# A change to a kernel

A Trainium2 kernel in raw Bass. Each change is traced through the code before it is run; then its result is given, and at the end why.

## The inputs

From the reference program:

~~~python
D_MODEL = 1024
BATCH = 1
SEQ = 128
DEPTH = 2
DEC_BATCH = 1
DEC_SEQ = 256
PAST_LEN = 128
GRID_W = 64
N_EVEN = (DEPTH + 1) // 2
N_ODD = DEPTH // 2
N_MOD = 6
EPS = 1e-6
SSD_HEADDIM = 64
SSD_HEADS = D_MODEL // SSD_HEADDIM
D_SSD = SSD_HEADS * SSD_HEADDIM
SSD_GROUPS = 4
SSD_STATE = 128
SSD_CHUNK = 128
CONV_W = 5
CONV_CH = D_SSD + 2 * SSD_GROUPS * SSD_STATE
D_SGU = D_MODEL
SGU_GROUPS = 4
SGU_GDIM = D_SGU // SGU_GROUPS
SGU_CHUNK = 128
IN_COLS = D_SSD + CONV_CH + 2 * SSD_HEADS + 2 * D_SGU
MLA_HEADS = 8
Q_RANK = 384
KV_RANK = 256
QK_NOPE = 128
QK_ROPE = 64
V_HEAD = 128
QK_DIM = QK_NOPE + QK_ROPE
ROPE_AXIS = QK_ROPE // 2
ROPE_THETA = 10000.0
Q_BLOCK = 128
D_FF = 2816
N_EXPERTS = 8
TOP_K = 2
MOE_BLOCK = 128
kernel_name = 'hybrid_ssd_sgu_mla_dit_step'
~~~

The reference program's inputs, by name, type and shape:

~~~text
x_prompt: float32 [1, 128, 1024]
x_sample: float32 [1, 256, 1024]
c: float32 [1, 1024]
state_ssm: float32 [1, 1, 2, 16, 64, 128]
cache_ckv: float32 [1, 1, 128, 256]
cache_kpe: float32 [1, 1, 128, 64]
c_ctx: float32 [1024]
w_mod: float32 [2, 1024, 6144]
b_mod: float32 [2, 6144]
w_in: float32 [1, 1024, 5152]
conv_w: float32 [1, 5, 2048]
conv_b: float32 [1, 2048]
dt_bias: float32 [1, 2, 16]
a_log: float32 [1, 2, 16]
d_skip: float32 [1, 16]
ssd_norm: float32 [1, 1024]
sgu_norm: float32 [1, 1024]
w_sp: float32 [1, 4, 128, 128]
b_sp: float32 [1, 4, 128]
w_out: float32 [1, 2048, 1024]
ffn_w_gate: float32 [1, 1024, 2816]
ffn_w_up: float32 [1, 1024, 2816]
ffn_w_down: float32 [1, 2816, 1024]
w_dq: float32 [1, 1024, 384]
q_a_norm: float32 [1, 384]
w_uq: float32 [1, 384, 1536]
w_dkv: float32 [1, 1024, 320]
kv_a_norm: float32 [1, 256]
w_ukv: float32 [1, 256, 2048]
q_norm: float32 [1, 192]
k_norm: float32 [1, 192]
w_o: float32 [1, 1024, 1024]
router: float32 [1, 1024, 8]
moe_w_gate: float32 [1, 8, 1024, 2816]
moe_w_up: float32 [1, 8, 1024, 2816]
moe_w_down: float32 [1, 8, 2816, 1024]
~~~

## The kernel

This version passes the check below. Parts that the changes do not touch are left out, as marked.

~~~python
from contextlib import ExitStack
import numpy as np
import concourse.bass as bass
from concourse import mybir
F32 = mybir.dt.float32
I32 = mybir.dt.int32
U32 = mybir.dt.uint32
ACT = mybir.ActivationFunctionType
ALU = mybir.AluOpType
AXX = mybir.AxisListType.X
P = 128
D = 1024
KT = D // P
NT = 3
TOK = NT * P
LAT = 2 * P
EPS = 1e-6
NMOD = 6 * KT
HEADS, HD, GROUPS, STATE = 16, 64, 4, 128
# ... lines 20 to 37 left out
BANKS = 8
# ... lines 39 to 41 left out
NPIECE = 3
MRING = 11
MSLOT = 2048
HC = 5
# ... lines 46 to 72 left out
def hybrid_trunk(nc, x_prompt, x_sample, c, state_ssm, cache_ckv, cache_kpe, c_ctx, w_mod, b_mod,
# ... lines 74 to 78 left out
    with ctx:
# ... lines 80 to 85 left out
        HTXN = sb("HTXN", [P, 2 * KT * TOK])
        HT = HTXN[:, 0:KT * TOK].rearrange("p (k t) -> p k t", k=KT)
# ... lines 88 to 91 left out
        beyond, before = CST[:, 4 * P:5 * P], CST[:, 5 * P:6 * P]
# ... lines 93 to 100 left out
        modT = sb("modT", [P, 2, NMOD, 2])
        GB = sb("GB", [P, 2, D])
# ... lines 103 to 106 left out
        bmodc = colT[:, 0, 16:112].rearrange("p (l m) -> p l m", l=2)
# ... lines 108 to 113 left out
        mrow = arena[:, keep_at:keep_at + 1024].rearrange("p (b n) -> p b n", b=2)
        wspT = arena[:, keep_at + 1024:keep_at + 1536].rearrange("p (g t) -> p g t", g=SGRP)
        wdt = arena[:, keep_at + 1536:keep_at + 1792].rearrange("p (k n) -> p k n", k=KT)
        svz = arena[:, keep_at + 2512:keep_at + 2512 + 62 * KT].rearrange("p (k n) -> p k n", k=KT)
        dt_lanes = GB[:, 0, 0:TOK]
# ... lines 119 to 121 left out
        def lay(sizes):
            out, at = [], 0
# ... lines 124 to 237 left out
        x_loaded, const_loaded, small_loaded, prow_loaded, wsp_loaded, st_loaded, cache_loaded, iota_loaded = sems(
# ... lines 239 to 243 left out
        xn_ready, x_updated, mod_ready, sv_ready = sems("xn_ready", "x_updated", "mod_ready", "sv_ready")
# ... lines 245 to 249 left out
        y_begun, r_ready, cd_ready, wm_ready, y_ready, yn_ready = sems("y_begun", "r_ready", "cd_ready", "wm_ready", "y_ready", "yn_ready")
# ... lines 251 to 255 left out
        xe_written, y_written = sems("xe_written", "y_written")
# ... lines 257 to 265 stand in the diff
        full_at = [0] * RING
        def chunk(label, *parts):
            s = len(chunks) % RING
            full_at[s] += 16 * len(parts)
            where[label] = (s, full_at[s])
            chunks.append((label, parts))
        def mod_chunk(layer, j):
            chunk(("mod", layer, j), (0, kmaj(w_mod[layer])[:, :, 512 * j:512 * j + 512]))
        def ff_chunks(label, wg, wu, wd):
# ... lines 275 to 281 stand in the diff
        win = kmaj(w_in[0])
        for j in range(4):
# ... lines 284 to 305 stand in the diff
        for j, (n0, w_) in enumerate(WO_COLS):
            chunk(("wo", j), (0, kmaj(w_o[0])[:, :, n0:n0 + w_]))
        assert len(chunks) % RING == 0 and sum(w_ for _, w_ in WO_COLS) == D
        STATIC = len(chunks)
        def part(label, k, n, at=0):
            return ring[:, where[label][0], at:at + k * n].rearrange("p (k n) -> p k n", k=k)
        fills, place, turn = [0] * BANKS, {}, [0]
        def filled(label):
            b, n = place[label]
            return bank_full[b], n
        def drained(label):
            b, n = place[label]
            return bank_free[b], n
# ... lines 319 to 324 left out
        for n, label in enumerate(MOE_FILLS):
            MOE_PER[(n + 6) % BANKS] += 1
            MOE_PLACE[label] = ((n + 6) % BANKS, MOE_PER[(n + 6) % BANKS])
        for label, b in ((("y", 0, 0), 2), (("y", 0, 1), 3), (("y", 1, 0), 0), (("y", 1, 1), 1), (("y", 2, 0), 4), (("y", 2, 1), 5),
                         (("T5", 0), 6), (("T5", 1), 7), (("X", 0, 0), 6), (("X", 0, 1), 7)):
# ... lines 330 to 349 left out
        TILES = [("k", 3), ("k", 0), ("k", 1), ("k", 2), ("q", 0), ("q", 1), ("q", 2)]
        HEAD_TILES = [(h, t) for h in range(MH) for t in range(NT)]
        AHEAD = 3
        TURNS = [(t, g) for t in range(NT) for g in range(GROUPS)]
# ... lines 354 to 367 left out
        def _(pe):
            mm, tp = nc.tensor.matmul, nc.tensor.transpose
            def fill(label, bank=None):
                if bank is None and turn[0] % BANKS == held_bank[0]:
                    turn[0] += 1
                b = turn[0] % BANKS if bank is None else bank
                turn[0] += bank is None
                fills[b] += 1
                place[label] = (b, fills[b])
                if fills[b] > 1:
                    pe.wait_ge(bank_free[b], fills[b] - 1)
                return PSUM[b], bank_full[b]
            def landed(label):
                pe.wait_ge(ring_full[where[label][0]], where[label][1])
            held_bank = [None]
# ... lines 383 to 407 left out
            def mod_rows(layer, j, at=None):
# ... lines 409 to 416 left out
                released[label] = filled(("mr", layer, j))
            def mod_columns(layer, j, at=None):
                pe.wait_ge(*drained(("mr", layer, j)))
                bank, full = fill(("mc", layer, j), at)
                side = MOD_ORDER.index(j) % 2
# ... lines 422 to 436 stand in the diff
                    last = mm(bank[q:q + 32, :], svz[:, k, 30 - 2 * n:62 - 2 * n], w[:, k, :],
                              start=(n == 0 and k < 4), stop=(n == len(group) - 1 and k >= 4))
                if n < len(group) - 1:
# ... lines 440 to 456 stand in the diff
                        for k in range(4):
                            m = which * KT + 4 * half + k
                            last = mm(bank[:, k * P:(k + 1) * P], modT[:, layer, m, s:s + 1].to_broadcast([P, P]), ident, start=True, stop=True)
                        last.then_inc(full, 1)
            def token_major(name, label, lhs, kt, width):
                landed(label)
                w = part(label, kt, width)
                for t in range(NT):
                    bank, full = fill((name, t))
# ... lines 466 to 498 left out
            for j in range(4):
# ... lines 500 to 504 left out
                for m in range(4):
                    bank, full = begun[m] if j == 0 else fill(("xbc", 4 * j + m, "p"))
                    for k in range(4 if j == 0 else 0, KT):
# ... lines 508 to 525 stand in the diff
                last = mm(bank[:, 32 * t:32 * t + 32], dt_lanes[:, t * P:(t + 1) * P], pick, start=True, stop=True)
            last.then_inc(full, 1)
# ... lines 528 to 535 stand in the diff
                for half in range(2):
                    bank, full = fill(("sg", t, half))
# ... lines 538 to 613 left out
                state_output(2 - d, d)
# ... lines 615 to 620 stand in the diff
                for h in range(HPG):
# ... lines 622 to 626 left out
                    w_release[i] = (w_used, i // 2 + 1)
# ... lines 628 to 634 stand in the diff
            landed(("wout", 0))
            w = part(("wout", 0), 16, 256)
            early_out = []
            for t in range(2):
                for half in range(2):
                    pe.wait_ge(*drained(("yu", t, half)))
                bank, full = fill((("wout", 0, "p"), t))
# ... lines 642 to 647 stand in the diff
                    blocks(("yy", t, half), [Y[:, t, (4 * half + k) * P:(4 * half + k + 1) * P] for k in range(4)])
# ... lines 649 to 658 left out
            bank, full = fill((("wout", 0, "p"), 2))
            for k in range(2 * KT):
                last = mm(bank[:, 0:256], YT[:, k, 2 * P:3 * P], w[:, k, :], start=(k == 0), stop=(k == 2 * KT - 1))
            last.then_inc(full, 1)
# ... lines 663 to 669 stand in the diff
                label = ("ffn", "gu", j)
                landed(label)
                for m in range(n):
                    for name, at in (("g", 0), ("u", 2048)):
                        w = part(label, KT, n * P, at)
                        bank, full = fill((name, f0 + m))
                        for k in range(KT):
# ... lines 677 to 684 stand in the diff
                banks = [fill(("down", dp, t)) for t in range(NT)]
                for fh in range(2):
                    label = ("ffn", "dn", dp, fh)
# ... lines 688 to 695 left out
                    if fh == 0:
# ... lines 697 to 708 stand in the diff
                    if i == 0:
                        landed("ukv")
                    pe.wait_ge(*drained(("ckvT", t)))
                    w = part("ukv", 2, 2048)
                    for j in range(4):
                        bank, full = fill(("kv", t, j))
# ... lines 715 to 731 left out
            token_major("dkv_p", "dkv", HT, KT, KVR + ROPE)
            token_major("dq_p", "dq", HT, KT, QR)
# ... lines 734 to 738 left out
                blocks(("qaT", t), [qa[:, t, k * P:(k + 1) * P] for k in range(3)])
# ... lines 740 to 745 stand in the diff
                blocks(("hT", i, 2), [kq_v[:, i % 2, D + k * P:D + (k + 1) * P] for k in range(4)])
            for i in range(len(TILES)):
                for q in range(3):
                    pe.wait_ge(*drained(("hT", i, q)))
            def scores(n):
                h, t = HEAD_TILES[n]
                bank, full = fill(("s", n))
# ... lines 753 to 757 left out
            def values(h):
                for t in range(NT):
                    pe.wait_ge(*drained(("pT", NT * h + t)))
                bank, full = fill(("o", h))
# ... lines 762 to 764 left out
                              start=(k == 0), stop=(k == 2))
# ... lines 766 to 771 stand in the diff
                pe.wait_ge(pr_ready, n + 1)
# ... lines 773 to 778 stand in the diff
            for j, (_, w_) in enumerate(WO_COLS):
                token_major(("wo", j, "p"), ("wo", j), OT, KT, w_)
            gate_rows(1, 5, 3, (0,))
            to_feature_major(3)
            ht_ready(3)
            bank, full = fill("lg_lanes")
            for k in range(KT):
                q = 32 * (k % 4)
                last = mm(bank[q:q + 8, 0:TOK], wrt[:, k, :], HT[:, k, :], start=(k < 4), stop=(k >= 4))
# ... lines 788 to 835 left out
            def act_of(f, i, w):
                j, m = f // 4, f % 4
                at = (j * NPIECE + i) * 512 if j < HC else HC * NPIECE * 512 + i * 256
# ... lines 839 to 934 left out
            def turn_rest(e, pieces):
                for n in range(2):
# ... lines 937 to 941 left out
                    for i in here:
                        pe.wait_ge(*moe_drained(("gu5", i), e))
                        w = pieces[i][1]
                        at = 256 * (i % 2)
# ... lines 946 to 1060 left out
        def _(act):
# ... lines 1062 to 1075 left out
            def evacuate(label, pairs):
                act.wait_ge(*filled(label))
                for out, src in pairs:
                    last = copy(out, src)
                last.then_inc(drained(label)[0], 1)
            def bank_of(label):
                return PSUM[place[label][0]]
            def mod_row(layer, j):
                n = MOD_ORDER.index(j)
# ... lines 1085 to 1094 stand in the diff
                        act.wait_ge(x_updated, NT * (n - 1) + t + 1)
# ... lines 1096 to 1105 left out
            def gates(n, sides=(0, 1)):
                for s in sides:
                    for half in range(2):
                        evacuate(("gb", n, s, half), [(GB[:, s, 512 * half:512 * half + 512], bank_of(("gb", n, s, half))[:, :])])
# ... lines 1110 to 1132 left out
            act.wait_ge(mod_ready, 1)
            modulated(0, 0, 0, (1,), 1)
            for out, src in ((dtb_r, dt_bias.rearrange("a d h -> a (d h)")), (alog_r, a_log.rearrange("a d h -> a (d h)")),
                             (dsk_r, d_skip), (qn_r, q_norm), (kn_r, k_norm), (kvn_r, kv_a_norm), (sgn_r, sgu_norm)):
                act.dma_start(out, src.to_broadcast([P, src.shape[1]])).then_inc(small_loaded, 16)
            for col, norm in enumerate((k_norm, q_norm)):
                act.dma_start(gcol[:, col:col + 1], norm[0, 0:NOPE].rearrange("(p o) -> p o", o=1)).then_inc(small_loaded, 16)
                for half in range(2):
                    act.dma_start(gcol[64 * half:64 * half + 64, 2 + col:3 + col],
                                  norm[0, NOPE:].rearrange("(p o) -> p o", o=1)).then_inc(small_loaded, 16)
            act.dma_start(wdt[:, :, :], win[:, :, 3072:3104]).then_inc(small_loaded, 16)
            act.dma_start(wrt[:, :, :], kmaj(router[0])).then_inc(small_loaded, 16)
            def conv_silu(ct):
                act.wait_ge(conv_done, ct + 1)
                act_fn(CV[:, ct, :], CV[:, ct, :], ACT.Silu).then_inc(cv_ready, 1)
            act.wait_ge(raw_zero, 1)
            for ct in range(CCT):
                if ct >= 4:
                    act.wait_ge(conv_done, ct - 3)
                b = bank_of(("xbc", ct, "p"))
                evacuate(("xbc", ct, "p"), [(raw[:, ct % 4, PAD:PAD + P], b[:, 0:P]),
# ... lines 1154 to 1162 stand in the diff
            act_fn(dtu, dtw, ACT.Exp).then_inc(dt_exp, 1)
            act.wait_ge(small_loaded, 16 * 15)
# ... lines 1165 to 1167 left out
            for j in range(2):
                for t in range(NT):
                    evacuate((("v", j, "p"), t), [(V[:, t, 512 * j:512 * j + 512], bank_of((("v", j, "p"), t))[:, :])])
# ... lines 1171 to 1174 left out
            root("v", NT)
# ... lines 1176 to 1183 stand in the diff
            act.wait_ge(cs_ready, 1)
# ... lines 1185 to 1188 left out
            for d in range(2):
                for half in range(2):
                    evacuate(("st", d, half), [(stT[:, d, 512 * half:512 * half + 512], bank_of(("st", d, half))[:, :])])
# ... lines 1192 to 1202 left out
            def cb_dt(i):
                t, g = TURNS[i]
                if i >= 2:
                    act.wait_ge(wm_ready, i - 1)
# ... lines 1207 to 1214 left out
            for i in range(len(TURNS)):
                act.wait_ge(*filled(("sc", i)))
                if i >= 2:
                    act.wait_ge(*w_release[i - 2])
# ... lines 1219 to 1226 stand in the diff
                    label = ("yu", t, half)
                    evacuate(label, [(YT[:, 8 + 4 * half:12 + 4 * half, t * P:(t + 1) * P], bank_of(label)[:, :].rearrange("p (k t) -> p k t", k=4))])
            for t in range(NT):
# ... lines 1230 to 1235 stand in the diff
                for k in range(4):
                    last = act_fn(YT[:, k, t * P:(t + 1) * P], bank_of(label)[:, k * P:(k + 1) * P], ACT.Copy, scale=ssdn[:, k:k + 1])
# ... lines 1238 to 1255 stand in the diff
            def expanded(i):
                kind, t = TILES[i]
                if i >= 2:
                    act.wait_ge(*filled(("hT", i - 2, 2)))
                for j in range(4):
                    if kind == "k":
                        b = bank_of(("kv", t, j))[:, :].rearrange("p (h n) -> p h n", h=2)
                        evacuate(("kv", t, j), [(KQN[:, i % 2, 2 * j:2 * j + 2, :], b[:, :, 0:NOPE]),
# ... lines 1264 to 1268 left out
                if kind == "k":
# ... lines 1270 to 1273 left out
                    copy(KQR[:, i % 2, :, :], kpe[:, t, :].unsqueeze(1).broadcast_to([P, MH, ROPE])).then_inc(kpe_ready, 1)
# ... lines 1275 to 1315 left out
            act.wait_ge(sq_done, squares[0])
# ... lines 1317 to 1322 stand in the diff
                b = bank_of(("pT", n))
                if t == 0:
                    pair = (PT[:, h % 2, 0:P], b[:, 0:P])
                else:
                    pair = (PT[:, h % 2, P:896].rearrange("p (k q) -> p k q", k=3)[:, :, (t - 1) * P:t * P],
                            b[:, 0:TOK].rearrange("p (k q) -> p k q", k=3))
                evacuate(("pT", n), [pair])
            for n, (h, t) in enumerate(HEAD_TILES):
                kn = P if t == 0 else TOK
# ... lines 1332 to 1336 left out
                if n >= 2:
# ... lines 1338 to 1343 stand in the diff
            modulated(3, 1, 3)
            evacuate("lg_lanes", [(lg_lanes, bank_of("lg_lanes")[:, 0:TOK])])
            for t in range(NT):
                evacuate(("h2", t, 0), [(H2[:, t, 0:512], bank_of(("h2", t, 0))[:, :])])
            evacuate(("ga0", 0), [(xe[:, 0, 0:4, :].rearrange("p k t -> p (k t)"), bank_of(("ga0", 0))[:, :])])
            gates(3, (1,))
# ... lines 1350 to 1359 left out
            for e in range(NE):
# ... lines 1361 to 1365 left out
                for j in range(1, HC):
                    for i in range(NPIECE):
                        gated(j, i, e)
                    for i in range(NPIECE):
                        at = ((j - 1) * NPIECE + i) * 512
# ... lines 1371 to 1374 left out
                for i in range(NPIECE):
                    at = ((HC - 1) * NPIECE + i) * 512
                    moe_evacuate(("T", HC - 1, i), e, act_a[:, at:at + 512], moe_bank_of(("T", HC - 1, i))[:, :])
                at = HC * NPIECE * 512
# ... lines 1379 to 1387 left out
        def _(dve):
# ... lines 1389 to 1398 left out
            def bank_of(label):
                return PSUM[place[label][0]]
# ... lines 1401 to 1412 left out
            def modulated(n, layer, i, tiles=range(NT), half=1):
                for t in tiles:
# ... lines 1415 to 1417 left out
                    for k in range(4 * half, 4 * half + 4):
                        last = v.tensor_scalar(HT[:, k, t * P:(t + 1) * P], bank_of(label)[:, (k % 4) * P:(k % 4 + 1) * P],
                                               modT[:, layer, (i + 1) * KT + k, s:s + 1], modT[:, layer, i * KT + k, s:s + 1], ALU.mult, ALU.add)
                    last.then_inc(drained(label)[0], 1)
            def add_bias(layer, j):
                label = ("mc", layer, j)
# ... lines 1424 to 1444 stand in the diff
                for t in range(NT):
# ... lines 1446 to 1475 left out
            def first_scales(js, half):
                for j in js:
                    add_bias(0, j)
                for j in js:
                    dve.wait_ge(*drained(("mc", 0, j)))
                sc = modT[:, 0, KT + 4 * half:KT + 4 * half + 4, :]
# ... lines 1482 to 1485 left out
            first_scales((1, 3), 1).then_inc(mod_ready, 1)
            dve.wait_ge(mod_ready, 1)
            modulated(0, 0, 0, (0, 2))
            for ct in range(CCT):
                dve.wait_ge(*drained(("xbc", ct, "p")))
# ... lines 1491 to 1498 left out
            dve.wait_ge(small_loaded, 16 * 15)
            dve.wait_ge(*filled("dt"))
            v.tensor_tensor(dtx.rearrange("p (t n) -> p t n", t=NT), bank_of("dt")[:, 0:96].rearrange("p (t n) -> p t n", t=NT),
                            dtb_r.unsqueeze(1).broadcast_to([P, NT, 32]), ALU.add).then_inc(drained("dt")[0], 1)
# ... lines 1503 to 1519 left out
            v.scalar_tensor_tensor(dtA.rearrange("p (t n) -> p t n", t=NT), dtt.rearrange("p (t n) -> p t n", t=NT), -1.0,
                                   aexp.unsqueeze(1).broadcast_to([P, NT, 32]), ALU.mult, ALU.mult).then_inc(dta_ready, 1)
            dve.wait_ge(sq_done, sq_at["v"])
# ... lines 1523 to 1529 stand in the diff
                    dve.wait_ge(*filled(label))
                    dve.wait_ge(*drained((("u", half, "p"), t)))
                    for g in range(2):
                        gg = 2 * half + g
# ... lines 1534 to 1540 stand in the diff
            dve.wait_ge(*filled("cs"))
# ... lines 1542 to 1554 left out
            for t in range(NT):
                dve.wait_ge(*drained(("xs", t, 0)))
                dve.wait_ge(*drained(("xs", t, 1)))
                v.tensor_tensor(Y[:, t, :].rearrange("p (h d) -> p h d", h=HEADS), XS[:, t, :].rearrange("p (h d) -> p h d", h=HEADS),
                                dsk_r.unsqueeze(2).broadcast_to([P, HEADS, HD]), ALU.mult).then_inc(y_begun, 1)
            dve.wait_ge(y_begun, NT)
            def add_state_output(t, d, halves_=(0, 1)):
                for half in halves_:
# ... lines 1563 to 1566 left out
                    v.tensor_tensor(o.rearrange("p (h d) -> p h d", h=8), bank_of(label)[:, :].rearrange("p (h d) -> p h d", h=8),
                                    e8_.unsqueeze(2).broadcast_to([P, 8, HD]), ALU.mult).then_inc(drained(label)[0], 1)
# ... lines 1569 to 1595 left out
            def scan_weights(i):
                dve.wait_ge(*drained(("sc", i)))
                dve.wait_ge(dve_step, cd_step[i])
                v.tensor_tensor(EW[:, i % 2, :], EW[:, i % 2, :], CD[:, i % 2, :], ALU.mult).then_inc(wm_ready, 1)
# ... lines 1600 to 1609 left out
            for i, (t, g) in enumerate(TURNS):
# ... lines 1611 to 1620 left out
                            dve.wait_ge(*drained((("z", j, "p"), tt)))
# ... lines 1622 to 1627 stand in the diff
                v.tensor_scalar(Y[:, t, :], Y[:, t, :], r[:, 0:1], None, ALU.mult).then_inc(yn_ready, 1)
# ... lines 1629 to 1634 left out
            for j in range(4):
                gated_update("wout", j, 256 * j, 256, j == 3, 0)
# ... lines 1637 to 1639 left out
            for f in range(FT):
# ... lines 1641 to 1648 stand in the diff
            normalise(2)
            modulated(2, 1, 0)
            def head_norm(i):
                kind, t = TILES[i]
# ... lines 1653 to 1705 left out
            def head_out(h):
                dve.wait_ge(*filled(("o", h)))
                v.tensor_copy(OT[:, h, :], bank_of(("o", h))[:, 0:TOK]).then_inc(drained(("o", h))[0], 1)
            maximum(0)
            maximum(1)
            for n, (h, t) in enumerate(HEAD_TILES):
                kn = P if t == 0 else TOK
                if n + 2 < len(HEAD_TILES):
                    maximum(n + 2)
                dve.wait_ge(*drained(("s", n)))
# ... lines 1716 to 1721 stand in the diff
            for j, (n0, w_) in enumerate(WO_COLS):
# ... lines 1723 to 1895 left out
        def _(pool):
# ... lines 1897 to 1901 left out
            def dt_a_steps(i):
                t, g = TURNS[i]
                if i >= 2:
                    pool.wait_ge(*filled(("sc", i - 2)))
                a = dtA.rearrange("p (t d h) -> p t d h", t=NT, d=2)[:, t, :, HPG * g:HPG * g + HPG]
                g_.tensor_tensor(steps_of[i % 2].rearrange("p (d h l) -> p d h l", d=2, h=HPG),
                                 CST[:, P:3 * P].rearrange("p (d l) -> p d l", d=2).unsqueeze(2).broadcast_to([P, 2, HPG, P]),
                                 a.unsqueeze(3).broadcast_to([P, 2, HPG, P]), ALU.mult).then_inc(r_ready, 1)
            def x_dt_decay(t, d):
                o = 32 * t + 16 * d
                g_.tensor_tensor(by_head(W[:, d, :]), by_head(XS[:, t, :]), over(den[:, o:o + 16]), ALU.mult).then_inc(xde_ready, 1)
# ... lines 1913 to 1919 stand in the diff
# ... lines 1920 to 1994 left out
        def _(sp):
            def load(n):
                label, parts = chunks[n]
                s = n % RING
                if n >= RING:
                    sp.wait_ge(*released[chunks[n - RING][0]])
                for at, src in parts:
                    k, w = src.shape[1], src.shape[2]
                    sp.dma_start(ring[:, s, at:at + k * w].rearrange("p (k n) -> p k n", k=k), src).then_inc(ring_full[s], 16)
            load(0)
            sp.dma_start(X[:, 0, :], x_prompt[0]).then_inc(x_loaded, 16)
            sp.dma_start(X[:, 1:3, :], x_sample[0].rearrange("(t p) d -> p t d", p=P)).then_inc(x_loaded, 16)
            for n in range(1, RING + 2):
                load(n)
            sp.dma_start(praw[:, 2:6, :], w_sp[0].rearrange("g t s -> t g s")).then_inc(wsp_loaded, 16)
            first_v = [l for l, _ in chunks].index(("v", 0))
            for n in range(RING + 2, first_v):
                load(n)
            sp.wait_ge(*filled("wsp"))
            sp.dma_start(st_raw, state_ssm[0, 0].rearrange("d (i hh) q n -> (hh q) d i n", hh=2)).then_inc(st_loaded, 16)
# ... lines 2015 to 2038 stand in the diff
# ... lines 2039 to 2048 left out
                sp.dma_start(mslot[n % MRING].rearrange("p (k n) -> p k n", k=k), src).then_inc(mslot_full[n % MRING], 16)
            for n in range(RING * SLOT // MSLOT):
                if n % 2 == 0:
# ... lines 2052 to 2057 stand in the diff
            sp.wait_ge(x_updated, 3 * NT)
            sp.dma_start(iota, iota_dram).then_inc(iota_loaded, 16)
            for n in range(MRING, PER):
                sp.wait_ge(moe_used, n - MRING + 1)
                moe_load(n)
            sp.wait_ge(order_ready, 1)
            for p in range(1, NE):
                turn_at.append(sp.value_load(order_i[0:1, p:p + 1], min_val=0, max_val=NE - 1))
            for n in range(PER, NE * PER):
                sp.wait_ge(moe_used, n - MRING + 1)
                moe_load(n)
            for t in range(NT):
                dst = y_prompt[0] if t == 0 else y_sample[0, (t - 1) * P:t * P, :]
                for h in range(2):
                    sp.wait_ge(x_updated, 3 * NT + 2 * NT + 2 * t + h + 1)
                    sp.dma_start(dst[:, 512 * h:512 * h + 512], X[:, t, 512 * h:512 * h + 512]).then_inc(y_out, 16)
            sp.wait_ge(state_out, 32)
            sp.wait_ge(kv_out, 32)
            sp.wait_ge(y_out, 96)
# ... lines 2077 to 2099 left out
~~~

## The check

Each version is built for the chip and then run in the instruction-level simulator with its race detector on. The run must end, and the outputs must be finite and agree with the reference within bounds. A version can fail by a data race, a semaphore race, a deadlock, NaN or inf, wrong values, a read of memory that it has not written, or a refusal by the build. The simulator fills memory that was never written with NaN and refuses most reads of bytes that still belong to an earlier tile.

## Change 1, to the kernel above

~~~diff
--- before.py
+++ after.py
@@ -257,9 +257,12 @@
         early_loaded, late_loaded = sems("early0", "early1", "early2"), sems("late0", "late1", "late2")
         y_filled, y_whole = sems("y_filled", "y_whole")
         xrow_loaded = [sem(f"xrow_loaded{i}") for i in range(NPIECE)]
-        MOD_WITH = {"v": 8, "u": 10}
         MOD_ORDER = [0, 2, 1, 3]
-        MOD_GROUP = [list(range(4, 12)), list(range(12))]
+        MOD_GROUP = {"scan": [(0, j) for j in range(4, 10)],
+                     "ffn": [(0, 10), (0, 11)] + [(1, j) for j in range(5)],
+                     "mla": [(1, j) for j in range(5, 12)]}
+        MOD_READY = {(0, 2): 2, (0, 5): 3, (1, 2): 4, (1, 5): 4}
+        SCAN_MODS = {0: 4, 1: 5, 2: 6, 4: 7, 6: 8, 8: 9}
         def kmaj(w):
             return w.rearrange("(k p) n -> p k n", p=P)
         chunks, where, released = [], {}, {}
@@ -275,7 +278,7 @@
             for j, (f0, n) in enumerate(GU):
                 chunk((label, "gu", j), (0, kmaj(wg)[:, :, P * f0:P * (f0 + n)]),
                       (2048, kmaj(wu)[:, :, P * f0:P * (f0 + n)]))
-                if label == "ffn":
+                if label == "ffn" and j < 5:
                     mod_chunk(1, j)
             for dp, fh in DN:
                 chunk((label, "dn", dp, fh), (0, kmaj(wd)[:, FH * fh:FH * (fh + 1), 256 * dp:256 * dp + 256]))
@@ -284,22 +287,28 @@
             for first in ((0, 2) if j == 0 else ()):
                 mod_chunk(0, first)
             chunk(("xbc", j), (0, win[:, :, D + 512 * j:D + 512 * j + 512]))
-            for behind in ((1, 3), (4,), (5,), (6, 7))[j]:
+            for behind in ((1, 3) if j == 0 else ()):
                 mod_chunk(0, behind)
         V0 = D + 2048 + 32 + D
         for name, c0 in (("v", V0), ("u", V0 - D), ("z", 0)):
             for j in range(2):
                 chunk((name, j), (0, win[:, :, c0 + 512 * j:c0 + 512 * j + 512]))
-                if name != "z":
-                    mod_chunk(0, MOD_WITH[name] + j)
+        for j in range(4, 10):
+            mod_chunk(0, j)
         for j in range(4):
             chunk(("wout", j), (0, kmaj(w_out[0])[:, :, 256 * j:256 * j + 256]))
+        for j in (10, 11):
+            mod_chunk(0, j)
         ff_chunks("ffn", ffn_w_gate[0], ffn_w_up[0], ffn_w_down[0])
+        for j in (5, 6, 7):
+            mod_chunk(1, j)
+        chunk("ukv", (0, kmaj(w_ukv[0])))
         chunk("dkv", (0, kmaj(w_dkv[0])))
-        chunk("ukv", (0, kmaj(w_ukv[0])))
         chunk("dq", (0, kmaj(w_dq[0])))
         for j in range(2):
             chunk(("uq", j), (0, kmaj(w_uq[0])[:, :, 768 * j:768 * j + 768]))
+        for j in (8, 9, 10, 11):
+            mod_chunk(1, j)
         WO_PARTS = 2 + (-(len(chunks) + 2)) % RING
         WO_W = -(-D // (16 * WO_PARTS)) * 16
         WO_COLS = [(n, min(WO_W, D - n)) for n in range(0, D, WO_W)][:WO_PARTS]
@@ -422,15 +431,15 @@
                 for m in range(4):
                     last = mm(bank[:, 2 * m:2 * m + 2], mrow[:, side, m * P:(m + 1) * P], pick[:, 0:2], start=True, stop=True)
                 last.then_inc(full, 1)
-            def mod_grouped(layer, j):
-                label, group = ("mod", layer, j), MOD_GROUP[layer]
-                n = group.index(j)
+            def mod_grouped(name, layer, j):
+                label, group = ("mod", layer, j), MOD_GROUP[name]
+                n = group.index((layer, j))
                 landed(label)
                 w = part(label, KT, 512)
                 if n == 0:
                     pe.wait_ge(svz_ready, 1)
-                    bank, full = fill(("mr", layer, "group"))
-                    held_bank[0] = place["mr", layer, "group"][0]
+                    bank, full = fill(("mr", name))
+                    held_bank[0] = place["mr", name][0]
                 bank = PSUM[held_bank[0]]
                 for k in range(KT):
                     q = 32 * (k % 4)
@@ -440,17 +449,17 @@
                     used_amid(label, last)
                 else:
                     last.then_inc(bank_full[held_bank[0]], 1)
-                    released[label] = filled(("mr", layer, "group"))
+                    released[label] = filled(("mr", name))
                     held_bank[0] = None
-            def mod_group_columns(layer):
-                pe.wait_ge(*drained(("mr", layer, "group")))
-                bank, full = fill(("mc", layer, "group"))
-                n = 2 * len(MOD_GROUP[layer])
+            def mod_group_columns(name):
+                pe.wait_ge(*drained(("mr", name)))
+                bank, full = fill(("mc", name))
+                n = 2 * len(MOD_GROUP[name])
                 for m in range(4):
                     last = mm(bank[:, 32 * m:32 * m + n], mrow[:, 0, m * P:(m + 1) * P], pick[:, 0:n], start=True, stop=True)
                 last.then_inc(full, 1)
             def gate_rows(layer, which, n, sides=(0, 1)):
-                pe.wait_ge(mod_ready, layer + 2)
+                pe.wait_ge(mod_ready, MOD_READY[layer, which])
                 for s in sides:
                     for half in range(2):
                         bank, full = fill(("gb", n, s, half))
@@ -508,18 +517,16 @@
                         last = mm(bank[:, 0:TOK], w[:, k, m * P:(m + 1) * P], HT[:, k, :], start=(k == 0), stop=(k == KT - 1))
                     last.then_inc(full, 1)
                 released[label] = filled(("xbc", 4 * j + 3, "p"))
-                if j > 0:
-                    mod_grouped(0, 3 + j)
                 if j == 0:
                     pe.wait_ge(wsp_loaded, 16)
                     blocks("wsp", [praw[:, 2 + g, :] for g in range(SGRP)])
-            pe.wait_ge(small_loaded, 16 * 15)
-            bank, full = fill("dt_lanes")
-            for k in range(KT):
-                q = 32 * (k % 4)
-                last = mm(bank[q:q + 32, 0:TOK], wdt[:, k, :], HT[:, k, :], start=(k < 4), stop=(k >= 4))
-            last.then_inc(full, 1)
-            mod_grouped(0, 7)
+                if j == 2:
+                    pe.wait_ge(small_loaded, 16 * 15)
+                    bank, full = fill("dt_lanes")
+                    for k in range(KT):
+                        q = 32 * (k % 4)
+                        last = mm(bank[q:q + 32, 0:TOK], wdt[:, k, :], HT[:, k, :], start=(k < 4), stop=(k >= 4))
+                    last.then_inc(full, 1)
             pe.wait_ge(*drained("dt_lanes"))
             bank, full = fill("dt")
             for t in range(NT):
@@ -528,8 +535,6 @@
             for name in ("v", "u"):
                 for j in range(2):
                     token_major((name, j, "p"), (name, j), HT, KT, 512)
-                    mod_grouped(0, MOD_WITH[name] + j)
-            mod_group_columns(0)
             pe.wait_ge(*drained("wsp"))
             for t in range(NT):
                 pe.wait_ge(vn_ready, t + 1)
@@ -615,6 +620,8 @@
             for i, (t, g) in enumerate(TURNS):
                 if i + 1 < len(TURNS):
                     decays(i + 1)
+                if i in SCAN_MODS:
+                    mod_grouped("scan", 0, SCAN_MODS[i])
                 if g % 2 == 0:
                     bank, full = fill(("y", t, g // 2))
                 pe.wait_ge(wm_ready, i + 1)
@@ -628,7 +635,7 @@
                 else:
                     last.then_inc(full, 1)
                     w_release[i] = filled(("y", t, g // 2))
-            gate_rows(0, 2, 0)
+            mod_group_columns("scan")
             for t in range(NT):
                 for half in range(2):
                     blocks(("yu", t, half), [U[:, t, (4 * half + k) * P:(4 * half + k + 1) * P] for k in range(4)])
@@ -642,6 +649,7 @@
                 early_out.append((bank, full))
                 for k in range(KT, 2 * KT):
                     mm(bank[:, 0:256], YT[:, k, t * P:(t + 1) * P], w[:, k, :], start=(k == KT), stop=False)
+            gate_rows(0, 2, 0)
             for t in range(NT):
                 pe.wait_ge(yn_ready, t + 1)
                 for half in range(2):
@@ -663,7 +671,8 @@
             released[("wout", 0)] = filled((("wout", 0, "p"), 2))
             for j in range(1, 4):
                 token_major(("wout", j, "p"), ("wout", j), YT, 16, 256)
-            gate_rows(0, 5, 1)
+            for j in (10, 11):
+                mod_grouped("ffn", 0, j)
             to_feature_major(1)
             ht_ready(1)
             for j, (f0, n) in enumerate(GU):
@@ -677,8 +686,12 @@
                             last = mm(bank[:, 0:TOK], w[:, k, m * P:(m + 1) * P], HT[:, k, :], start=(k == 0), stop=(k == KT - 1))
                         last.then_inc(full, 1)
                 released[label] = filled(("u", f0 + n - 1))
-                mod_grouped(1, j)
-            mod_group_columns(1)
+                if j < 5:
+                    mod_grouped("ffn", 1, j)
+                if j == 7:
+                    mod_group_columns("ffn")
+                if j == 9:
+                    gate_rows(0, 5, 1)
             pe.wait_ge(*drained(("u", FT - 1)))
             pe.wait_ge(*drained(("u", FT - 2)))
             for dp in range(4):
@@ -697,12 +710,14 @@
                         used_amid(label, last)
                     else:
                         released[label] = filled(("down", dp, NT - 1))
-            gate_rows(1, 2, 2)
+            for j in (5, 6):
+                mod_grouped("mla", 1, j)
             to_feature_major(2)
             pe.wait_ge(cache_loaded, 32)
             def turn_ckv(t):
                 blocks(("ckvT", t), [ckv[:, t, k * P:(k + 1) * P] for k in range(2)])
             turn_ckv(3)
+            mod_grouped("mla", 1, 7)
             def expand(i):
                 kind, t = TILES[i]
                 if kind == "k":
@@ -740,6 +755,9 @@
             for i in range(len(TILES)):
                 if i + 1 < len(TILES):
                     expand(i + 1)
+                if i == len(TILES) - 1:
+                    for j in (8, 9, 10, 11):
+                        mod_grouped("mla", 1, j)
                 pe.wait_ge(kq_ready, i + 1)
                 for q in range(2):
                     blocks(("hT", i, q), [KQN[:, i % 2, 4 * q + k, :] for k in range(4)])
@@ -766,6 +784,7 @@
                 last.then_inc(full, 1)
             for n in range(AHEAD):
                 scores(n)
+            mod_group_columns("mla")
             for n, (h, t) in enumerate(HEAD_TILES):
                 if n + AHEAD < len(HEAD_TILES):
                     scores(n + AHEAD)
@@ -773,6 +792,7 @@
                 blocks(("pT", n), [PR[:, n % 4, k * P:(k + 1) * P] for k in range(1 if t == 0 else 3)])
                 if t == 1 and h > 0:
                     values(h - 1)
+            gate_rows(1, 2, 2)
             values(MH - 1)
             for h in range(MH):
                 pe.wait_ge(*drained(("o", h)))
@@ -1085,10 +1105,9 @@
                 if n >= 2:
                     act.wait_ge(*filled(("mc", layer, MOD_ORDER[n - 2])))
                 evacuate(("mr", layer, j), [(mrow[:, n % 2, :], bank_of(("mr", layer, j))[:, :])])
-            def mod_group(layer):
-                if layer == 0:
-                    act.wait_ge(*filled(("mc", 0, MOD_ORDER[2])))
-                evacuate(("mr", layer, "group"), [(mrow[:, 0, :], bank_of(("mr", layer, "group"))[:, :])])
+            def mod_group(name, before_it):
+                act.wait_ge(*filled(before_it))
+                evacuate(("mr", name), [(mrow[:, 0, :], bank_of(("mr", name))[:, :])])
             def norm_squares(n):
                 for t in range(NT):
                     if n > 0:
@@ -1154,9 +1173,10 @@
                                             (raw[:, ct % 4, 2 * PAD + P:2 * PAD + P + LAT], b[:, P:TOK])])
                 if ct == 3:
                     evacuate("wsp", [(wspT[:, :, :].rearrange("p g t -> p (g t)"), bank_of("wsp")[:, :])])
+                if ct == 11:
+                    evacuate("dt_lanes", [(dt_lanes, bank_of("dt_lanes")[:, 0:TOK])])
                 if ct >= 2:
                     conv_silu(ct - 2)
-            evacuate("dt_lanes", [(dt_lanes, bank_of("dt_lanes")[:, 0:TOK])])
             conv_silu(14)
             conv_silu(15)
             act.wait_ge(dt_arg, 1)
@@ -1176,8 +1196,6 @@
             for j in range(2):
                 for t in range(NT):
                     evacuate((("u", j, "p"), t), [(U[:, t, 512 * j:512 * j + 512], bank_of((("u", j, "p"), t))[:, :])])
-                if j == 1:
-                    mod_group(0)
             for t in range(NT):
                 evacuate(("xs", t, 0), [(XS[:, t, 0:512], bank_of(("xs", t, 0))[:, :])])
                 evacuate(("xs", t, 2), [(BT[:, t, :], bank_of(("xs", t, 2))[:, :])])
@@ -1219,8 +1237,7 @@
                 act_fn(EW[:, i % 2, :], bank_of(("sc", i))[:, :], ACT.Exp).then_inc(drained(("sc", i))[0], 1)
                 if i + 1 < len(TURNS):
                     cb_dt(i + 1)
-            act.wait_ge(wm_ready, len(TURNS))
-            gates(0)
+            mod_group("scan", ("sc", len(TURNS) - 1))
             act.wait_ge(state_out, 32)
             for t in range(NT):
                 for half in range(2):
@@ -1230,6 +1247,7 @@
                 act.wait_ge(y_ready, t + 1)
                 square_sum(("y", t), 0, Y[:, t, :], Z[:, t, :])
                 root(("y", t), 1)
+            gates(0)
             for t in range(NT):
                 label = ("yy", t, 0)
                 act.wait_ge(*filled(label))
@@ -1238,18 +1256,19 @@
                 last.then_inc(drained(label)[0], 1)
             norm_squares(1)
             root(("n", 1), NT)
-            gates(1)
             modulated(1, 0, 3)
             for f in range(FT):
                 act.wait_ge(*filled(("g", f)))
                 if f >= 2:
                     act.wait_ge(*drained(("u", f - 2)))
                 act_fn(sg[:, f % 2, :], bank_of(("g", f))[:, 0:TOK], ACT.Silu).then_inc(drained(("g", f))[0], 1)
-            mod_group(1)
+                if f == 12:
+                    mod_group("ffn", ("mc", "scan"))
+                if f == 19:
+                    gates(1)
             norm_squares(2)
             root(("n", 2), NT)
             act.wait_ge(mod_ready, 3)
-            gates(2)
             modulated(2, 1, 0)
             def ckv_turned(t):
                 evacuate(("ckvT", t), [(ckvT[:, :, t * P:(t + 1) * P], bank_of(("ckvT", t))[:, 0:2 * P].rearrange("p (k t) -> p k t", k=2))])
@@ -1317,6 +1336,7 @@
             for i in range(1, len(TILES)):
                 expanded(i)
                 turned(i - 1)
+            mod_group("mla", ("mc", "ffn"))
             turned(len(TILES) - 1)
             def probs_turned(n):
                 h, t = HEAD_TILES[n]
@@ -1338,6 +1358,7 @@
                     probs_turned(n - 2)
             probs_turned(len(HEAD_TILES) - 2)
             probs_turned(len(HEAD_TILES) - 1)
+            gates(2)
             norm_squares(3)
             root(("n", 3), NT)
             gates(3, (0,))
@@ -1424,21 +1445,23 @@
                 dve.wait_ge(*filled(label))
                 v.tensor_tensor(modT[:, layer, 4 * j:4 * j + 4, :], bank_of(label)[:, 0:8].rearrange("p (m s) -> p m s", s=2),
                                 bmodc[:, layer, 4 * j:4 * j + 4].unsqueeze(2).broadcast_to([P, 4, 2]), ALU.add).then_inc(drained(label)[0], 1)
-            def add_group_bias(layer):
-                label, j0, n = ("mc", layer, "group"), MOD_GROUP[layer][0], len(MOD_GROUP[layer])
+            def add_group_bias(name, scales, ready):
+                label, n = ("mc", name), 0
                 dve.wait_ge(*filled(label))
-                for m in range(4):
-                    last = v.tensor_tensor(modT[:, layer, 4 * j0 + m:NMOD:4, :],
-                                           bank_of(label)[:, 32 * m:32 * m + 2 * n].rearrange("p (j s) -> p j s", s=2),
-                                           bmodc[:, layer, 4 * j0 + m:NMOD:4].unsqueeze(2).broadcast_to([P, n, 2]), ALU.add)
+                for layer in range(2):
+                    js = [j for l, j in MOD_GROUP[name] if l == layer]
+                    for m in range(4 if js else 0):
+                        at = modT[:, layer, 4 * js[0] + m:4 * (js[-1] + 1):4, :]
+                        last = v.tensor_tensor(at, bank_of(label)[:, 32 * m + 2 * n:32 * m + 2 * (n + len(js))].rearrange("p (j s) -> p j s", s=2),
+                                               bmodc[:, layer, 4 * js[0] + m:4 * (js[-1] + 1):4].unsqueeze(2).broadcast_to([P, len(js), 2]), ALU.add)
+                    n += len(js)
                 last.then_inc(drained(label)[0], 1)
-            def one_plus_scale(layer, scales):
-                dve.wait_ge(*drained(("mc", layer, "group")))
-                for i in scales:
+                dve.wait_ge(*drained(label))
+                for layer, i in scales:
                     sc = modT[:, layer, i * KT:(i + 1) * KT, :]
                     last = v.tensor_scalar(sc, sc, 1.0, None, ALU.add)
                 last.then_inc(mod_ready, 1)
-                dve.wait_ge(mod_ready, layer + 2)
+                dve.wait_ge(mod_ready, ready)
             def gated_update(name, j, n0, width, final, n):
                 if j == 0:
                     added.clear()
@@ -1523,7 +1546,6 @@
             r = inverse_root("v", NT, D)
             for t in range(NT):
                 v.scalar_tensor_tensor(V[:, t, :], V[:, t, :], r[:, t:t + 1], sgn_r, ALU.mult, ALU.mult).then_inc(vn_ready, 1)
-            add_group_bias(0)
             for t in range(NT):
                 for half in range(2):
                     label = ("sg", t, half)
@@ -1534,7 +1556,6 @@
                         uu = U[:, t, gg * SGD:(gg + 1) * SGD]
                         last = v.scalar_tensor_tensor(uu, bank_of(label)[:, g * SGD:(g + 1) * SGD], bspc[:, gg:gg + 1], uu, ALU.add, ALU.mult)
                     last.then_inc(drained(label)[0], 1)
-            one_plus_scale(0, (4,))
             for t in range(NT):
                 dve.wait_ge(*filled(("xs", t, 1)))
                 v.tensor_copy(XS[:, t, 512:1024], bank_of(("xs", t, 1))[:, :]).then_inc(drained(("xs", t, 1))[0], 1)
@@ -1622,6 +1643,7 @@
                 if g % 2 == 0 and i > 0:
                     add_scan(TURNS[i - 1][0], TURNS[i - 1][1] // 2)
             add_scan(NT - 1, 1)
+            add_group_bias("scan", ((0, 4),), 2)
             for t in range(NT):
                 dve.wait_ge(sq_done, sq_at[("y", t)])
                 r = inverse_root(("y", t), 1, D)
@@ -1641,8 +1663,8 @@
                 dve.wait_ge(*drained(("g", f)))
                 dve.wait_ge(*filled(("u", f)))
                 v.tensor_tensor(aT[:, f, :], sg[:, f % 2, :], bank_of(("u", f))[:, 0:TOK], ALU.mult).then_inc(drained(("u", f))[0], 1)
-            add_group_bias(1)
-            one_plus_scale(1, (1, 4))
+                if f == 17:
+                    add_group_bias("ffn", ((1, 1),), 3)
             for dp in range(4):
                 gated_update("down", dp, 256 * dp, 256, dp == 3, 1)
             dve.wait_ge(x_updated, 2 * NT)
@@ -1716,6 +1738,8 @@
                 then(v.reciprocal(psum_[:, n:n + 1], psum_[:, n:n + 1]))
                 pr = PR[:, n % 4, 0:kn]
                 v.tensor_scalar(pr, pr, psum_[:, n:n + 1], None, ALU.mult).then_inc(pr_ready, 1)
+                if n == 4:
+                    add_group_bias("mla", ((1, 4),), 4)
                 if t == 2 and h > 0:
                     head_out(h - 1)
             head_out(MH - 1)
@@ -1913,7 +1937,7 @@
             pool.wait_ge(dta_ready, 1)
             pool.wait_ge(vn_ready, NT)
             dt_a_steps(0)
-            pool.wait_ge(*filled(("mc", 0, "group")))
+            pool.wait_ge(*filled(("mc", 0, MOD_ORDER[3])))
             dt_a_steps(1)
             for t in range(NT):
                 pool.wait_ge(*drained(("xs", t, 0)))
@@ -2015,24 +2039,25 @@
             for k in range(2):
                 sp.dma_start(y_rows[TOK * k:TOK * k + P], x_prompt[0]).then_inc(y_filled, 16)
                 sp.dma_start(y_rows[TOK * k + P:TOK * k + TOK], x_sample[0]).then_inc(y_filled, 16)
-            first_wout = [l for l, _ in chunks].index(("wout", 2))
-            for n in range(first_v, first_wout):
+            mid_scan = [l for l, _ in chunks].index(("mod", 0, 7))
+            for n in range(first_v, mid_scan):
                 load(n)
             for d in range(2):
                 sp.wait_ge(*drained(("cst", d, 0)))
                 sp.wait_ge(*drained(("cst", d, 1)))
                 sp.dma_start(new_state[0, 0, d].rearrange("(i hh) q n -> (hh q) i n", hh=2), cst[:, d, :, :]).then_inc(state_out, 16)
-            first_mla = [l for l, _ in chunks].index("dkv")
-            for n in range(first_wout, first_mla):
+            first_mla = [l for l, _ in chunks].index(("mod", 1, 5))
+            second_uq = [l for l, _ in chunks].index(("uq", 1))
+            for n in range(mid_scan, first_mla):
                 load(n)
             sp.dma_start(ckv[:, 3, :], cache_ckv[0, 0]).then_inc(cache_loaded, 16)
             sp.dma_start(kpe[:, 3, :], cache_kpe[0, 0]).then_inc(cache_loaded, 16)
-            for n in range(first_mla, first_mla + 3):
+            for n in range(first_mla, second_uq):
                 load(n)
             sp.wait_ge(ckv_ready, 3)
             sp.dma_start(new_ckv[0, 0], ckv[:, 0, :]).then_inc(kv_out, 16)
             sp.dma_start(new_kpe[0, 0], kpe[:, 0, :]).then_inc(kv_out, 16)
-            for n in range(first_mla + 3, STATIC):
+            for n in range(second_uq, STATIC):
                 load(n)
             turn_at = [0]
             def moe_load(n):
@@ -2052,6 +2077,7 @@
                     sp.wait_ge(*released[chunks[STATIC - RING + n // 2][0]])
                 moe_load(n)
             sp.wait_ge(kq_ready, len(TILES))
+            sp.wait_ge(*filled(("mc", "mla")))
             sp.wait_ge(kv_out, 32)
             for n in range(RING * SLOT // MSLOT, MRING):
                 moe_load(n)
~~~

### Trace

1. Hunks in order.
- MOD_GROUP becomes three groups: "scan" (6 chunks), "ffn" (7), "mla" (7). MOD_READY and SCAN_MODS are new.
- Chunk order moves the mod chunks behind z, behind wout, among gu 0..4, before ukv and behind uq.
- mod_grouped and mod_group_columns are keyed by group name, gate_rows by MOD_READY[layer, which]. The group's PSUM bank stays in `held_bank`.
- PE: mod chunks enter the scan turns; dt_lanes moves to j == 2; columns and gate rows move.
- ACT: `mod_group(name, before_it)` runs after the scan, at f == 12, and before the last `turned`.
- DVE: add_group_bias absorbs one_plus_scale, with ready values 2, 3, 4.
- Pool waits on the fourth early mod column. SP splits its loads at ("mod", 0, 7), ("mod", 1, 5) and ("uq", 1).

2. Group indices. "ffn" holds (0,10), (0,11), then (1,0)..(1,4), so n runs 0..6. In add_group_bias, layer 0 reads columns 32m+0..3 and layer 1 reads 32m+4..13. The slice `4*js[0]+m : 4*(js[-1]+1) : 4` gives 2 and 5 entries, matching the shapes. "scan" gives 6, "mla" 7; svz accepts n up to 15 by `30 - 2 * n`. Values and bounds are consistent.

3. Are scales ready before their gates? MOD_READY (0,2) is 2, set after the scan bias (j = 4..9 covers parts 2, 3, 4). (0,5) uses j = 10, 11 and waits 3. (1,2) uses j = 4, 5 and (1,5) uses j = 10, 11; both wait 4. `modulated(2, 1, 0)` needs layer 1's j = 0..3 and waits 3 on ACT. These agree.

4. mrow reuse. Each steps buffer holds 2*4*128 = 1024 columns, mrow's size, but the line placing steps_of is left out. Pool's new wait covers the four early column fills. The scan write of mrow waits on `("sc", len(TURNS) - 1)`, and later groups wait on the previous "mc". The ordering is coherent if the two share bytes.

5. SP order. From u1 the chunks run u1, z0, z1, mod 4, 5, 6, 7. SLOT and RING are left out, as are the cst evacuations, so whether SP's cst wait can stall mod 7 is not decidable here. Chunk order follows printed PE consumption: mods 4..9, wout, mods 10, 11, gu with mods.

6. The held bank in the scan. Does the rotation reach the "mr" bank before ACT can drain it? `fill` skips it only while `turn[0] % BANKS == held_bank[0]`; the last chunk sets `held_bank[0] = None`. From then on a fill there executes `pe.wait_ge(bank_free[b], fills[b] - 1)`, which needs the "mr" evacuation.

ACT issues that evacuation after its whole turns loop, in `mod_group("scan", ("sc", len(TURNS) - 1))`, which starts with `act.wait_ge(*filled(before_it))`. So ACT cannot drain it before PE has filled ("sc", 11).

7. Run PE's loop with "mr" in bank b. Turn 0: decays(1), then chunk 4 takes b and the cursor goes to b+1. The decays body is left out; it must fill ("sc", i), at least one bank, since ACT evacuates that label per turn.

With one fill per decays, the fills while held are y0; sc2; sc3, y2; sc4; sc5, y4; sc6; sc7, y6; sc8; sc9. That is 12. Seven take b+1..b+7, the eighth skips b and takes b+1, and the twelfth takes b+5. In turn 8, chunk 9 runs after decays(9) and before y8, and clears the hold. Then y8 takes b+6, sc10 (turn 9) takes b+7, and sc11 (turn 10) takes b.

PE therefore waits for "mr" to be drained before filling sc11, while ACT waits for sc11 before draining "mr". The cycle closes.

8. Does a different hidden count rescue it? One additional fill per t inside decays adds two (turns 3 and 7): 14 held fills end on b+7, so y8 itself lands on b. One additional fill per turn gives 20 held fills, ending on b+6; y8 takes b+7 and the first fill of decays(10) takes b. Both stop before sc11. Four additional fills in total while held would end on b+2 and could escape, so the hidden body leaves a small doubt.

9. The same question for "ffn". The group bank is taken at chunk (0,10), before to_feature_major(1), and released after gu 4. With 2048 columns per half at KT = 8, a gu chunk has at most two f, so the hold ends after f = 9, provided GU uses pairs. ACT drains it after handling f == 12, so g12 must be filled first.

If to_feature_major fills two banks per tile (its body is left out), there are 6 + 20 = 26 held fills, ending on b+5. Then g10 takes b+6, u10 b+7 and g11 b: PE would stop before g12 while ACT needs g12. That is a second likely cycle.

10. "mla" differs. The hold ends before the last tile's hT fills, and ACT drains after `turned(5)`, before `turned(6)`. A PE wait there is met by work already issued. The moved dt_lanes evacuation at ct == 11 follows PE's fill at j == 2, whose last label is xbc 11, so ACT finds it in order.

11. Weighing. Indices, readiness values and mrow order hold up. The scan group's bank comes round to PE at or before sc11, while its drain sits behind sc11 in ACT's program. This does not depend on timing, since bank numbers are fixed at build. The ffn cycle would come later. The forecast is a deadlock in the scan; the remaining doubt is the hidden fill count in decays.

Verdict before the run: it deadlocks (chance of passing: 17 in 100).

### Result

The version deadlocked.

~~~text
DeadlockException: Deadlock detected!
simulate(): machine quiescent with 5 timeline(s) still parked — deadlock:
  Core 0: PE waits for ACT, ACT waits for PE.
  The program has branches, so an instruction said to be still to come may never run.
  Core 0: PE is stuck at I-831 (EventSemaphore, just before kernel.py:613): bank_free2 (Sem125) is 11 and must be >= 12. ACT I-40879 (Activation, kernel.py:1237) would add 1, but comes 1 instruction after I-40878, where ACT is stuck; 91 more instructions would add to it.
  Core 0: ACT is stuck at I-40878 (EventSemaphore, just before kernel.py:1237): bank_full2 (Sem117) is 12 and must be >= 13. PE I-833 (Matmult, kernel.py:614) would add 1, but comes 2 instructions after I-831, where PE is stuck; 426 more instructions would add to it.
  Core 0: SP is stuck at I-44690 (DMACopy, kernel.py:2027): bank_full7 (Sem122) is 13 and must be >= 16. PE I-865 (Matmult, kernel.py:400) would add 1, but comes 28 instructions after I-831, where PE is stuck; 530 more instructions would add to it.
  Core 0: DVE is stuck at I-42615 (EventSemaphore, just before kernel.py:1620): bank_free2 (Sem125) is 11 and must be >= 13. ACT I-40879 (Activation, kernel.py:1237) would add 1, but comes 1 instruction after I-40878, where ACT is stuck; 91 more instructions would add to it.
  Core 0: PL is stuck at I-44191 (EventSemaphore, just before kernel.py:1981): dest_ready (Sem191) is 0 and must be >= 1. DVE I-43461 (TensorCopy, kernel.py:1802) would add 1, but comes 503 instructions after I-42615, where DVE is stuck.
~~~

## Trying a fix

Step 7 found it: PE's bank_free2 wait, 11 against 12, precedes sc11 on held bank 2, while ACT's bank_full2 wait for 13 is sc11. `mrow` likely shares bytes with Pool's odd steps buffer, so the drain likely has to stay behind sc11; the hold can last until the drain instead, and for step 9's ffn too.

~~~diff
--- before.py
+++ after.py
@@ -451,7 +451,7 @@
                     last.then_inc(bank_full[held_bank[0]], 1)
                     released[label] = filled(("mr", name))
-                    held_bank[0] = None
             def mod_group_columns(name):
                 pe.wait_ge(*drained(("mr", name)))
+                held_bank[0] = None
                 bank, full = fill(("mc", name))
                 n = 2 * len(MOD_GROUP[name])
@@ -642,4 +642,5 @@
             landed(("wout", 0))
             w = part(("wout", 0), 16, 256)
+            gate_rows(0, 2, 0)
             early_out = []
             for t in range(2):
@@ -650,5 +651,4 @@
                 for k in range(KT, 2 * KT):
                     mm(bank[:, 0:256], YT[:, k, t * P:(t + 1) * P], w[:, k, :], start=(k == KT), stop=False)
-            gate_rows(0, 2, 0)
             for t in range(NT):
                 pe.wait_ge(yn_ready, t + 1)
~~~

No fill can reach a group's bank before `mod_group_columns` has waited for its drain, in all three groups. Four gate fills behind `early_out` would bring ("yy", 1, 0) onto the first open wout bank, likely before it is drained, so `gate_rows(0, 2, 0)` moves ahead of both. Seven banks suffice for the printed rotations. The left-out arena layout during "mla", where `mrow` and `svz` now live longer, and the MoE bank numbers remain the main risks. Chance of passing: 62 in 100.

The patched version passed the check.

The run confirms that the patched version ends and agrees with the reference; it was not run on a chip. The longer hold cures the fault and keeps one bank out of the rotation for longer. Moving `gate_rows(0, 2, 0)` gives up its place behind `early_out`; that move rests on left-out lines, and no run tested it alone. "No fill can reach" is too wide: the skip needs `bank is None`. "sc11" and ffn's cycle were inferred past left-out lines.

## Why change 1 failed

The rule is the code's: `pe.wait_ge(bank_free[b], fills[b] - 1)` makes a bank's next fill wait for its last drain. If that fill can come before the drain, the drain must not stand behind a wait for that fill, or for later work of PE, in the consumer's program. Skipping the bank until the drain is one way to keep to this; "mla" in change 1 needed no skip after its last chunk, as step 10 says. In the kernel before the change, `mod_group_columns(0)` directly followed the last chunk, so no fill came between.

Waits that cannot be met would hang a chip too; the Trainium skill's page on hangs lists them.

The trace in hindsight. The forecast of a deadlock was right, by the true cause. Steps 6 and 7 decided it, and both hold on the held bank.

The result settles step 8's doubt: there was no escape, and the stuck fill is an "sc", not y8. The message does not give i; that it is sc11 is inferred from step 7's count. Steps 7 and 8 guessed the left-out body of `decays`; step 9 guessed `to_feature_major` and GU.

Step 9's ffn cycle was never reached in a run. The patched version rules it out, because the hold lasts to `if j == 7`. The old layer 1 group needed twelve GU chunks for 22 f, so they cannot all be pairs, as step 9 supposed. With at most two f per chunk the last four chunks carry at most eight, so at least 14 f come by j == 7. So g12 is filled before PE waits there, and ACT can drain at f == 12. The trace did not weigh the gate rows placed between the `early_out` fills and "yy", and no run shows whether that place alone would hang.

To carry over. When work that keeps a PSUM bank out of a rotation is spread through a loop, find the first fill that can reuse the bank once it is no longer skipped. Either the bank stays skipped until its drain, or the drain comes in the consumer's program before any wait for that fill or for what follows it.
